# A change to a kernel

A Trainium2 kernel in raw Bass. Each change is traced through the code before it is run; then its result is given, and at the end why.

## The inputs

From the reference program:

~~~python
D_MODEL = 1024
BATCH = 1
SEQ = 512
DEPTH = 2
N_MIXERS = 2
EPS = 1e-6
POOL_WINDOWS = (2, 4, 8, 16)
N_POOL_GROUPS = len(POOL_WINDOWS)
POOL_GROUP_DIM = D_MODEL // N_POOL_GROUPS
HEAD_DIM = 64
N_HEADS = D_MODEL // HEAD_DIM
D_ATTN = N_HEADS * HEAD_DIM
ATTN_PATTERNS = ((128, 1), (512, 4), (2048, 16))
N_ATTN_GROUPS = len(ATTN_PATTERNS)
HEAD_GROUPS = tuple(N_HEADS // N_ATTN_GROUPS + (1 if g < N_HEADS % N_ATTN_GROUPS else 0) for g in range(N_ATTN_GROUPS))
ROPE_THETA = 10000.0
D_FF = -(-8 * D_MODEL // (3 * 256)) * 256
N_POOL_LAYERS = (DEPTH + 1) // 2
N_ATTN_LAYERS = DEPTH // 2
NEG_INF = -1e30
MIX_WIDTH = D_MODEL
SGU_CHUNK = 128
SGU_WIDTH = MIX_WIDTH // 2
SGU_GROUPS = 4
SGU_GROUP_DIM = SGU_WIDTH // SGU_GROUPS
ATT_WIDTH = MIX_WIDTH - SGU_WIDTH
ATT_HEAD_DIM = 64
ATT_HEADS = ATT_WIDTH // ATT_HEAD_DIM
IDX_HEADS = 4
IDX_HEAD_DIM = 64
TOPK_MAX = 256
ROPE_THETA_2 = 500000.0
ROPE_FRACTION = 4
D_FF_2 = 2816
Q_BLOCK = 128
RMS_EPS = 1e-6
def setup_inputs(seed=0):
    out = dict(first_inputs(seed))
    for name, value in second_inputs(seed + 1).items():
        if name != "x":
            out[name + "_2"] = value
    return out
def setup_inputs(seed=0):
    import zlib
    import numpy as np
    out = dict(_drawn_inputs(seed))
    spreads = {}
    factors = {'ada_b_2': 3.999,
     'norm_ffn1_2': 8.0,
     'norm_mix_2': 6.584,
     'sgu_b_2': 8.0,
     'norm_ffn2_2': 8.0,
     'final_norm_2': 2.73}
    for name, (base, spread) in spreads.items():
        noise = np.random.default_rng([zlib.crc32(name.encode()), seed]).standard_normal(out[name].shape)
        drawn = base * np.exp(spread * noise) if base else spread * noise
        out[name] = __import__('jax').numpy.asarray(drawn.astype(out[name].dtype))
    for name, factor in factors.items():
        out[name] = (out[name] * factor).astype(out[name].dtype)
    return out
~~~

## The kernel

This version passes the check below. Parts that the changes do not touch are left out, as marked.

~~~python
from contextlib import ExitStack
import numpy as np
import concourse.bass as bass
from concourse import mybir
P = 128
S = 512
D = 1024
KC = D // P
NB = S // P
DFF = 2816
NF = DFF // P
HD = 64
EPS = 1e-6
NEG = -1e30
TAKEN = -3e38
SLAB = 1024
# ... lines 17 to 23 stand in the diff
ACT = mybir.ActivationFunctionType
ALU = mybir.AluOpType
AX_X = mybir.AxisListType.X
POOL_WINDOWS = (2, 4, 8, 16)
HEAD_GROUPS = ((0, 6), (6, 11), (11, 16))
TOPK = 128
# ... lines 30 to 35 stand in the diff
for _name, _n in (("norm_mix", 16), ("norm_ffn", 16), ("norm_final", 8), ("pool_scale", 8), ("c", 8),
                  ("f1", 16), ("mix2", 16), ("f2", 16), ("final2", 8)):
    VEC_ROWS[_name] = _at
    _at += _n
N_VEC = _at
# ... lines 41 to 81 left out
def two_pi_parts():
    left, parts = 2.0 * np.pi, []
    for bits in (9, 9, 9):
        e = np.floor(np.log2(left))
        step = 2.0 ** (e - bits + 1)
# ... lines 87 to 91 left out
def program(nc, x, norm_mix, norm_ffn, norm_final, pool_w_in, pool_w_group, pool_scale, pool_w_out,
# ... lines 93 to 95 left out
    with ExitStack() as ctx:
# ... lines 97 to 106 left out
        xT = place("xT", [P, KC, S])
# ... lines 108 to 113 left out
        ada_w = place("ada_w", [P, 2, 4, 512])
        ada_acc = place("ada_acc", [P, 512])
# ... lines 116 to 123 left out
        work = place("work", [P, 4, S])
        vec = place("vec", [P, N_VEC])
        adab = place("adab", [P, 2 * N_MOD * KC])
        mod = place("mod", [P, 2 * N_MOD * KC])
# ... lines 128 to 133 left out
        ada_cols = place("ada_cols", [P, S // 32])
# ... lines 135 to 139 left out
        quarter_sum = squares[:, 1, :]
        ada_turned = place("ada_turned", [P, S // 32, 32], at=sq_at)
        rstd_all = sumsq
        act_lo = place("act_lo", [P, NF, S], FR, at=reg)
        act_hi = place("act_hi", [P, NF, S], FR, at=reg + NF * S * 4)
# ... lines 145 to 210 left out
        bank = [ctx.enter_context(nc.psum_tensor(f"bank{i}", [P, S], F32)) for i in range(8)]
# ... lines 212 to 216 left out
        s_xin = [sem(f"x_{half}_columns_loaded") for half in ("first", "last")]
# ... lines 218 to 220 left out
        s_lo = sem("slab_lo_ready")
        s_used = sem("slab_used_by_pe")
        s_x = sem("x_chunk_ready")
        s_sq = sem("square_ready")
# ... lines 225 to 236 left out
        s_alo = sem("act_lo_ready")
        s_adaload = [sem(f"ada_half{h}_loaded") for h in range(2)]
        s_adastep = sem("ada_partial_sum")
        s_adaturn = sem("ada_sum_turned")
        s_adacols = sem("ada_sum_by_quarters")
        s_adamm = sem("ada_reduced")
        s_mod = sem("modulation_ready")
# ... lines 244 to 292 left out
        s_gate = sem("gate_scaled_by_rstd")
        s_up = sem("up_scaled_by_rstd")
        s_wide = sem("rstd_in_sbuf")
# ... lines 296 to 311 left out
        s_mul = sem("gate_times_up_ready")
# ... lines 313 to 315 left out
        def kview(w):
            return w.rearrange("(k p) c -> p k c", p=P)
# ... lines 318 to 331 left out
        N0, R0 = {}, {}
# ... lines 333 to 353 left out
        def order(f):
            return BLOCKED.index(f)
# ... lines 356 to 376 left out
        OUT_BANK = {"pool_out": 4, "out0": 0, "out1": 0, "out2": 0}
# ... lines 378 to 448 left out
        def _(sp):
            def load(r, src, i=0, shape=None, wait=True):
                if r >= RAW and wait:
                    last = r - RAW
                    f = next((f for f in BLOCKED if 4 <= last - R0[f"ffn{f}"] < 44), None)
                    if f is None:
                        sp.wait_ge(s_lo, slab_of(last) + 1 + 4 * i)
                    else:
                        blocks_free(f, (last - R0[f"ffn{f}"]) % 4, (last - R0[f"ffn{f}"]) // 4 - 1)
                dst = raw[:, r % RAW, :].rearrange("p (k c) -> p k c", c=shape)
                return sp.dma_start(dst, src).then_inc(s_load[r % RAW], 16)
            def blocks_free(f, x, b):
                if x in (0, 3):
                    sp.wait_ge(s_lo, N0[f"ffn{f}"] + 4 + (1 if x == 0 else 6) + 7 * b)
                else:
                    sp.wait_ge(s_t, 40 * order(f) + (3 if x == 1 else 4) + 4 * b)
# ... lines 465 to 471 left out
            def load_ffn(f):
                nb = R0[f"ffn{f}"]
                g, u = kview(gate_of[f]), kview(up_of[f])
                if f in BLOCKED:
# ... lines 476 to 481 left out
                    with sp.Fori(0, NF // 2 - 2) as i:
                        for x in range(4):
                            half = x // 2
                            blocks_free(f, x, i)
                            load(nb + 4 + x, (g, u)[x % 2][:, 4 * half:4 * half + 4, bass.ds(i * 256 + 512, 256)], shape=256, wait=False)
# ... lines 487 to 502 left out
            halves = pairs_of(pool_w_out[0], 0, 4)
            load_list("pool_out", [halves[j ^ 1] for j in range(8)], 256)
# ... lines 505 to 508 left out
            for layer in range(2):
# ... lines 510 to 513 left out
                for j, src in enumerate(pairs_of(w, OFF_IQ, 1)):
                    load(nb + j, src, shape=256)
                nk = nb + 2
                sp.wait_ge(s_lo, slab_of(nk - RAW) + 1)
                dst = raw[:, nk % RAW, :].rearrange("p (k c) -> p k c", c=P)
                ikw = kview(w)[:, :, OFF_IK:OFF_IK + HD]
                sp.dma_start(dst[:, :, 0:HD], ikw).then_inc(s_load[nk % RAW], 16)
                sp.dma_start(dst[:, :, HD:HD + IDX_HEADS], kview(w)[:, :, OFF_IW:OFF_IW + IDX_HEADS]).then_inc(s_ik2, 16)
                sp.dma_start(dst[:, :, HD + IDX_HEADS:P], ikw[:, :, IDX_HEADS:HD]).then_inc(s_ik2, 16)
# ... lines 523 to 525 left out
                for j, src in enumerate(rest):
# ... lines 527 to 530 left out
            for b in range(NB):
                sp.wait_ge(s_ynat, b + 1)
                sp.wait_ge(s_ynat2, b + 1)
                sp.dma_start(out[0, b * P:(b + 1) * P, :], y_nat[:, b, :]).then_inc(s_out[b], 16)
            for b in range(NB):
# ... lines 536 to 557 stand in the diff
                        pool.dma_start(a1["masks"][:, (2 + g) * P:(3 + g) * P], masks_c[g, :, 0:P]).then_inc(s_phaseld, 16)
                    return
                l = m - 1
                pool.dma_start(a2["causal"][:], masks_c[3]).then_inc(s_phaseld, 16)
                pool.dma_start(a2["masks"][:, 0, 0:P], masks_c[3, :, 0:P]).then_inc(s_phaseld, 16)
                pool.dma_start(a2["sguw"][:], sgu_w_2[l].rearrange("g t s -> t g s")).then_inc(s_phaseld, 16)
                pool.dma_start(a2["bbc"][:].rearrange("p g t -> p (g t)"),
# ... lines 565 to 573 stand in the diff
                for n in range(nb + POOL_LO[0], nb + POOL_LO[1]):
                    pool.wait_ge(s_hi, n + 1)
                    if n == nb + POOL_LO[0]:
                        pool.wait_ge(s_lo, n)
                    nc.gpsimd.tensor_tensor(w_lo[:, n % SPL, :], raw_slab(n), w_hi[:, n % SPL, :].bitcast(F32),
                                            ALU.subtract).then_inc(s_lo, 1)
            for l in range(2):
                pool.dma_start(brows[0:N_MOD * KC, l, :],
                               ada_b_2[l].rearrange("(k p) -> k p", p=P)).then_inc(s_vecs2, 16)
            for name, v in (("norm_final", norm_final), ("final2", final_norm_2)):
# ... lines 584 to 599 stand in the diff
            pool.wait_ge(s_alo, ACT0[5] + NF)
            pool.dma_start(final_gain, final_norm_2[None, :].to_broadcast([P, D])).then_inc(s_gain, 16)
        PHASE_LD = [64, 64 + 64, 64 + 128]
        @block.scalar
        def _(act):
# ... lines 605 to 609 left out
            def split_hi(nb, i=0):
# ... lines 611 to 614 left out
                for m in (1, 2):
                    if nb == N0[f"proj{m}"] + 2:
                        act.wait_ge(s_ik2, 32 * m)
                if nb >= SPL:
                    act.wait_ge(s_used, nb - SPL + 1 + 4 * i)
                nc.scalar.activation(w_hi[:, nb % SPL, :], raw_slab(nb), ACT.Copy).then_inc(s_hi, 1)
            def square_chunk(q, k):
                if q == 5:
                    total, part, size = work[:, 0, :], work[:, 1 + (k - 1) % 2, :], gain_col("norm_final", k)
                else:
                    act.wait_ge(s_x, 8 * q + k + 1)
                    total, part, size = sumsq[:], sq[:, (k - 1) % 2, :], 1.0
                if k == 0:
                    if q and q != 5:
                        act.wait_ge(s_sd, nth(q - 1))
                    if q == 5:
                        act.wait_ge(s_alo, ACT0[1] + NF)
                    nc.scalar.activation(total, xT[:, 0, :], ACT.Square, scale=size).then_inc(s_sq, 1)
                else:
                    if k >= 3:
                        act.wait_ge(s_sum, sum_count(q, k - 2))
                    nc.scalar.activation(part, xT[:, k, :], ACT.Square, scale=size).then_inc(s_sq, 1)
# ... lines 637 to 639 left out
            def gained_hi(q, k):
                act.wait_ge(s_x, 8 * q + k + 1)
                r = GAIN_ROW[q] + k
                nc.scalar.activation(h_hi[:, k, :], xT[:, k, :], ACT.Identity, scale=vec[:, r:r + 1]).then_inc(s_hhi, 1)
# ... lines 644 to 657 left out
            def norm_tail(q, hname, shift):
# ... lines 659 to 668 left out
                for k in range(KC):
# ... lines 670 to 673 left out
                    else:
                        if k == 0:
                            act.wait_ge(s_mod, 18 if shift < 72 else 36)
                        nc.scalar.activation(h_hi[:, k, :], src, ACT.Identity,
                                             bias=mod[:, shift + k:shift + k + 1]).then_inc(s_hhi, 1)
# ... lines 679 to 685 left out
            def act_his(f, kk):
                m = N0[f"ffn{f}"] + 4 + 63
                act.wait_ge(s_mul, 22 * order(f) + 2 * kk + 2)
                if kk < 3:
                    act.wait_ge(s_lo, m + (1, 4, 6)[kk] + 1)
                else:
                    for c in (2 * kk, 2 * kk + 1):
                        act.wait_ge(s_used, m + (1, 2, 4, 5)[(c - 6) // 4] + 1)
                for c in (2 * kk, 2 * kk + 1):
                    nc.scalar.activation(act_hi[:, c, :], act_f[:, c, :], ACT.Copy).then_inc(s_ahi, 1)
            def blocked_ffn(f):
# ... lines 697 to 699 left out
                def product_hi(p, j, i):
# ... lines 701 to 708 left out
                    if p == 0 and j < 3 and isinstance(i, int) and i == 0:
                        if j == 2:
                            act.wait_ge(s_used, n + 4)
# ... lines 712 to 714 left out
                def sum_hi(x):
# ... lines 716 to 719 left out
                    for k in range(4):
                        add = shift_sums[:, l, which, k:k + 1] if x == 0 else mod[:, shift + 4 + k:shift + 5 + k]
                        nc.scalar.activation(s_tile[:, x, 0, k, :], sum_f[:, x, k, :], ACT.Identity, bias=add).then_inc(s_shi, 1)
                def body(p, i, last=False):
                    m, e, muls = n + 4 + 7 * p, 30 * o + 3 * p, 22 * o + 2 * (p + 1)
                    one = bank[(1 + p) % 2]
                    act.wait_ge(s_used, m + 1 + 14 * i)
                    act.wait_ge(s_mul, muls - 1 + 4 * i)
                    nc.scalar.activation(work[:, 0, :], one[:], ACT.Copy).then_inc(s_evac, 1)
                    product_hi(p, 3, i)
                    if last:
                        act_his(f, 0)
                    act.wait_ge(s_used, m + 2 + 14 * i)
                    act.wait_ge(s_mul, muls + 4 * i)
                    nc.scalar.activation(work[:, 1, :], bank[2][:], ACT.Copy).then_inc(s_evac, 1)
                    product_hi(p, 4, i)
                    act.wait_ge(s_used, m + 3 + 14 * i)
                    nc.scalar.activation(work[:, 2, :], one[:], ACT.Copy).then_inc(s_evac, 1)
                    product_hi(p, 5, i)
                    product_hi(p, 6, i)
                    act.wait_ge(s_comb, e + 1 + 6 * i)
                    nc.scalar.activation(work[:, 0, :], work[:, 0, :], ACT.Silu).then_inc(s_sil, 1)
                    if last:
                        act_his(f, 1)
                        split_hi(n + 74)
                        act_his(f, 2)
                        split_hi(n + 75)
                    else:
                        product_hi(p + 1, 0, i)
                        product_hi(p + 1, 1, i)
                    act.wait_ge(s_used, m + 7 + 14 * i)
                    nc.scalar.activation(work[:, 3, :], one[:], ACT.Silu).then_inc(s_sil, 1)
                    if not last:
                        product_hi(p + 1, 2, i)
# ... lines 754 to 771 left out
            def ffn(f, q_next):
                nb, at, dt, aa = N0[f"ffn{f}"], AT0[f"ffn{f}"], DT0[f"ffn{f}"], ACT0[f]
                def body(i, first=False):
                    split_hi(nb + 2, i)
                    split_hi(nb + 3, i)
                    if first:
                        deviation(2 * f + 1)
                    for c in range(2):
                        if f < 2:
                            act.wait_ge(s_gate, NF * f + c + 1 + 2 * i)
                            nc.scalar.activation(work[:, c, :], work[:, c, :], ACT.Silu).then_inc(s_actT, 1)
                        else:
                            act.wait_ge(s_used, nb + 2 + 4 * i)
                            nc.scalar.activation(work[:, c, :], bank[c][:], ACT.Silu).then_inc(s_actT, 1)
                    split_hi(nb + 4, i)
                    split_hi(nb + 5, i)
                    for c in range(2):
                        act.wait_ge(s_dveT, dt + c + 1 + 2 * i)
                        nc.scalar.activation(act_hi[:, bass.ds(i * 2 + c, 1), :], work[:, 2 + c:3 + c, :], ACT.Copy).then_inc(s_ahi, 1)
# ... lines 791 to 833 left out
            def project(m, groups, bufs):
# ... lines 835 to 845 left out
                for g, (slabs, tiles) in enumerate(groups + [(0, [])]):
# ... lines 847 to 909 left out
                    for kind, idx in tiles:
# ... lines 911 to 919 left out
                        if kind in ROTATED:
                            if kind == "ik":
                                rows = slice(HD, HD + IDX_HEADS)
# ... lines 923 to 928 left out
            def mix(m):
                t = ATT[m]
                u0, b_, nu, nh = t["u0"], a2, t["nu"], t["nh"]
# ... lines 932 to 980 left out
            def dilated_attention():
# ... lines 982 to 993 left out
                def o_out(h):
                    act.wait_ge(s_pv, h + 1)
                    dst = b_["oT"][HD * (h % 2):HD * (h % 2) + HD, h // 2, :]
                    src = bank[4 + h % 2][0:HD, :]
                    if h >= DILATED:
                        dst, src = dst.rearrange("p (j r) -> p j r", r=4), src.rearrange("p (r j) -> p j r", r=4)
# ... lines 1000 to 1119 left out
        def _(dve):
# ... lines 1121 to 1145 left out
            def rstd_columns(q):
                inv = sd4[:, 1, :]
                if q == 5:
                    first = sd4[:, 3, :]
# ... lines 1150 to 1189 left out
            def act_los(f, kk):
                for c in (2 * kk, 2 * kk + 1):
                    dve.wait_ge(s_ahi, ACT0[f] + c + 1)
                    V.tensor_tensor(act_lo[:, c, :], act_f[:, c, :], act_hi[:, c, :].bitcast(F32), ALU.subtract).then_inc(s_alo, 1)
            def blocked_ffn(f):
# ... lines 1195 to 1218 left out
                def product_lo(p, j, i):
# ... lines 1220 to 1222 left out
                    V.tensor_tensor(lo, src, hi.bitcast(F32), ALU.subtract).then_inc(s_lo, 1)
                def sum_lo(x):
# ... lines 1225 to 1228 left out
                    for k in range(4):
                        dve.wait_ge(s_shi, 10 * o + 4 * x + k + 1)
                        add = shift_sums[:, l, which, k:k + 1] if x == 0 else mod[:, shift + 4 + k:shift + 5 + k]
                        V.scalar_tensor_tensor(out=s_tile[:, x, 1, k, :], in0=sum_f[:, x, k, :], scalar=add,
                                               in1=s_tile[:, x, 0, k, :].bitcast(F32), op0=ALU.add, op1=ALU.subtract).then_inc(s_slo, 1)
                def body(p, i, last=False):
                    m, e, b = n + 4 + 7 * p, 30 * o + 3 * p, p + 1
                    one = bank[(1 + p) % 2]
                    sil = 22 * o + 2 * b
                    def add(at, src, j, copied):
                        dve.wait_ge(s_evac, e + copied + 6 * i)
                        dve.wait_ge(s_used, m + j + 1 + 14 * i)
                        V.tensor_tensor(work[:, at, :], work[:, at, :], src[:], ALU.add).then_inc(s_comb, 1)
                    def times(at, other, half):
                        dve.wait_ge(s_sil, sil + half + 1 + 4 * i)
                        dve.wait_ge(s_comb, e + 3 + 6 * i)
                        V.tensor_tensor(act_f[:, bass.ds(i * 4 + 2 * b, 2), 256 * half:256 * half + 256],
                                        work[:, at, :].rearrange("p (c s) -> p c s", c=2),
                                        work[:, other, :].rearrange("p (c s) -> p c s", c=2), ALU.mult).then_inc(s_mul, 1)
                    product_lo(p, 3, i)
                    weight_sum(p, 6, i)
                    product_lo(p, 4, i)
                    if last:
                        act_los(f, 0)
                    product_lo(p, 5, i)
                    add(0, bank[3], 3, 1)
                    product_lo(p, 6, i)
                    add(1, one, 4, 2)
                    if last:
                        act_los(f, 1)
                        split_lo(n + 74)
                    else:
                        weight_sum(p + 1, 1, i)
                        product_lo(p + 1, 0, i)
                    add(2, bank[2], 5, 3)
                    times(0, 2, 0)
                    if last:
                        act_los(f, 2)
                        split_lo(n + 75)
                    else:
                        product_lo(p + 1, 1, i)
                        weight_sum(p + 1, 2, i)
                        product_lo(p + 1, 2, i)
                        weight_sum(p + 1, 4, i)
                    times(3, 1, 1)
# ... lines 1274 to 1276 left out
                V.tensor_tensor(sum_f[:, 0], block(0, 256), block(4, 256), ALU.add).then_inc(s_ssum, 1)
# ... lines 1278 to 1289 left out
                for c in range(2):
                    dve.wait_ge(s_sil, 22 * o + c + 1)
                    dve.wait_ge(s_used, n + 4)
                    V.tensor_tensor(act_f[:, c, :], work[:, c, :], bank[2 + c][:], ALU.mult).then_inc(s_mul, 1)
# ... lines 1294 to 1297 left out
                with dve.Fori(0, 4) as i:
                    body(0, i)
                    body(1, i)
                body(0, 4)
# ... lines 1302 to 1310 stand in the diff
                        if k:
                            dve.wait_ge(s_adastep, 8 * done + k + 8 * i)
                        w = ada_w[:, half, j, :]
                        if k == 0:
                            ins = V.tensor_scalar(ada_acc[:], w, cact[:, 0:1], None, ALU.mult)
                        else:
# ... lines 1317 to 1326 stand in the diff
                        dve.wait_ge(s_spread, 2 * f + 2)
                        V.tensor_copy(rstd_all[:], bank[6][:]).then_inc(s_wide, 1)
                        dve.wait_ge(s_wide, f + 1)
                    if f < 2:
                        for c in range(2):
# ... lines 1332 to 1343 stand in the diff
                    if f < 2:
                        for c in range(2):
                            dve.wait_ge(s_used, nb + 4 + 4 * i)
                            V.tensor_tensor(work[:, 2 + c, :], bank[2 + c][:], rstd_all[:], ALU.mult).then_inc(s_up, 1)
                    for c in range(2):
                        dve.wait_ge(s_actT, at + c + 1 + 2 * i)
                        if f < 2:
                            dve.wait_ge(s_up, NF * f + c + 1 + 2 * i)
                            V.tensor_tensor(work[:, 2 + c, :], work[:, 2 + c, :], work[:, c, :], ALU.mult).then_inc(s_dveT, 1)
# ... lines 1353 to 1392 stand in the diff
                    else:
                        dve.wait_ge(s_used, nb + 44 + 11 * (half + 1))
                for s in range(22):
                    if f in BLOCKED and s + 3 < NF // 2:
# ... lines 1397 to 1408 stand in the diff
                            gained_lo(q_next, s - 12)
                if q_next is None:
                    dve.wait_ge(s_gain, 16)
                    for b in range(NB):
# ... lines 1413 to 1427 left out
            def modulation_gains(l):
                m = 72 * l
                dve.wait_ge(s_mod, 18 * (l + 1))
                for n, (vecname, sc) in enumerate((("f1", 8), ("mix2", 32), ("f2", 56))):
                    r = VEC_ROWS[vecname] + 8 * l
                    ins = V.scalar_tensor_tensor(out=coefs[:, l, n, :], in0=mod[:, m + sc:m + sc + 8], scalar=1.0,
                                                 in1=vec[:, r:r + 8], op0=ALU.add, op1=ALU.mult)
                    if l == 0 and n == 0:
                        link(ins)
                        V.tensor_tensor(coefs[:, 0, 0, :], coefs[:, 0, 0, :], gain("norm_final"), ALU.mult)
                for n, s in enumerate((0, 48)):
                    V.tensor_tensor(shift_sums[:, l, n, :], mod[:, m + s:m + s + 4], mod[:, m + s + 4:m + s + 8], ALU.add)
                V.tensor_scalar(coefs[:, l, 3, :], mod[:, m + 16:m + 24], 0.5, None, ALU.mult)
                link(V.tensor_scalar(coefs[:, l, 4, :], mod[:, m + 64:m + 72], 0.5, None, ALU.mult))
            def out_phase(name, q_next, gate):
                nb, dt = N0[name], DT0[name]
                for j in range(4):
# ... lines 1445 to 1447 left out
                    for c in (2 * j, 2 * j + 1):
                        dve.wait_ge(s_used, nb + 2 * j + 2)
# ... lines 1450 to 1479 left out
            def project(m, groups, bufs):
# ... lines 1481 to 1484 left out
                def scaled_values(tiles, masks=0):
                    first = post[0]
                    post[0] += len(tiles)
                    for n, (_, idx) in enumerate(tiles):
                        dve.wait_ge(s_postmm, first + n + 1)
                        if idx >= 2:
                            dve.wait_ge(s_post, first + n - 1)
# ... lines 1492 to 1527 left out
                        link(V.tensor_tensor(bufs["turned"][:], aux[:], bufs["cos"][:, 1, :], ALU.mult))
                        V.tensor_tensor(rot, rot, bufs["turned"][:], ALU.add).then_inc(s_rot, 1)
# ... lines 1530 to 1555 left out
                staged, taken, rotated, first = [0], [0], [0], 0
# ... lines 1557 to 1634 left out
            def sgu(m, bufs, g):
                dve.wait_ge(s_sgumm, 4 * (m - 1) + g + 1)
                dve.wait_ge(s_actT, AT0[f"proj{m}"] + TILE_U + g + 1)
                dst = work[:, g, :]
# ... lines 1639 to 1657 left out
            def mix(m, gate):
                t = ATT[m]
                u0, bufs, nu, nh = t["u0"], a2, t["nu"], t["nh"]
# ... lines 1661 to 1749 left out
            def dilated_attention():
# ... lines 1751 to 1802 left out
                for g, (lo, hi) in enumerate(HEAD_GROUPS):
                    last = V.tensor_tensor(coef[:, :, lo:hi], coef[:, :, lo:hi],
# ... lines 1805 to 1852 left out
            def gain(name, l=0):
                r = VEC_ROWS[name] + 8 * l
                return vec[:, r:r + 8]
            def window(j, n):
# ... lines 1857 to 1860 left out
                for step in range(g + 1):
                    sh, dst = 2 ** step, winA[:, step % 2, :]
# ... lines 1863 to 1927 left out
        def _(pe):
            T = nc.tensor
# ... lines 1930 to 1939 left out
            def first_pair(nb, banks, mh, ml, hi_ready, lo_ready, between=None):
                def both(k, parts):
                    hi, lo = slab(nb + k // 4, 256)
                    for c in range(2):
                        at = slice(c * P, (c + 1) * P)
                        dst, wh, wl = bank[banks[c]][:], hi[:, k % 4, at], lo[:, k % 4, at]
# ... lines 1946 to 1952 left out
                for k in range(KC + 1):
                    if k < KC:
                        if k % 4 == 0:
                            pe.wait_ge(s_lo, nb + k // 4 + 1)
# ... lines 1957 to 1963 left out
            def half_pair(nb, half, banks, mh, ml, ready=None, i=0, midway=None):
                hi, lo = slab(nb + half, 256)
                pe.wait_ge(s_lo, nb + half + 1 + 4 * i)
                order = [(c, j) for c in range(2) for j in range(4)]
                if ready is not None:
                    order = [(c, j) for j in range(4) for c in range(2)]
# ... lines 1970 to 1977 left out
                ins.then_inc(s_used, 1)
# ... lines 1979 to 2009 left out
            def mean(q):
                pe.wait_ge(s_x, 8 * (4 if q == 5 else q) + 4)
# ... lines 2012 to 2017 left out
            def blocked_ffn(f, hname):
# ... lines 2019 to 2026 left out
                def product(p, j, i):
                    m, e, b = n + 4 + 7 * p + j, 30 * o + 3 * p, p + 1
                    one = bank[(1 + p) % 2]
                    dst = (one, bank[2], one, bank[3], one, bank[2], one)[j]
                    pe.wait_ge(s_lo, m + 1 + 14 * i)
                    if j == 0:
                        pe.wait_ge(s_sil, 22 * o + 2 * b - 1 + 4 * i)
                    elif j == 1:
                        pe.wait_ge(s_mul, 22 * o + 2 * b - 1 + 4 * i)
                    elif j == 3:
                        pe.wait_ge(s_mul, 22 * o + 2 * b + 4 * i)
                    elif j == 6:
# ... lines 2039 to 2041 left out
                    if isinstance(i, int) and i == 0 and p == 0 and j in (1, 2, 4, 5):
                        pe.wait_ge(s_slo, 10 * o + {1: 4, 2: 8, 4: 9, 5: 10}[j])
                    hi, lo = (t.rearrange("p (k c) -> p k c", c=256) for t in product_slab(f, j))
                    mh, ml = moving(j)
                    for c in range(2):
                        at = slice(c * P, (c + 1) * P)
                        out_c = dst[:, c * 256:(c + 1) * 256]
                        for k in range(4):
                            T.matmul(out_c, hi[:, k, at], mh[:, k, :], start=j in (0, 1, 3) and c == 0 and k == 0, stop=False,
                                     skip_group_check=True)
                            T.matmul(out_c, hi[:, k, at], ml[:, k, :], start=False, stop=False, skip_group_check=True)
                            ins = T.matmul(out_c, lo[:, k, at], mh[:, k, :], start=False, stop=k == 3, skip_group_check=True)
                    ins.then_inc(s_used, 1)
# ... lines 2055 to 2060 left out
                with pe.Fori(1, 4) as i:
                    for p in range(2):
                        for j in range(7):
                            product(p, j, i)
                for p in range(2):
                    for j in range(7):
# ... lines 2067 to 2074 stand in the diff
                    q = 2 * f + 1
                    if first and f < 2:
                        pe.wait_ge(s_x, 8 * q + 6)
                    if first:
                        first_pair(nb, (0, 1), h_hi, h_lo, H0[hname], H0[hname])
                    else:
                        pair(nb, (0, 1), h_hi, h_lo, None, i)
                    if not first:
                        pe.wait_ge(s_dveT, dt + 2 * i)
                    if first and f < 2:
                        square_sums(q)
                        half_pair(nb + 2, 0, (2, 3), h_hi, h_lo, None, i)
                        spread(q)
                        half_pair(nb + 2, 1, (2, 3), h_hi, h_lo, None, i)
# ... lines 2089 to 2126 stand in the diff
                            ins = mm3(dst, hi[:, j, c * P:(c + 1) * P],
                                      lo[:, j, c * P:(c + 1) * P], mh, ml, kk == 0 and j == 0, signal and j == 1)
                        if signal and c < 3:
# ... lines 2130 to 2139 stand in the diff
                            for c in range(4):
                                ins = T.transpose(bank[4 + b][:, c * P:(c + 1) * P], xT[:, c, b * P:(b + 1) * P], ident)
                            ins.then_inc(s_first, 1)
                    down(half, 9)
                    down(half, 10, signal=True)
            def out_phase(name, mh, ml, ready, free, between=None):
                nb, dt = N0[name], DT0[name]
                for s, v in free:
                    pe.wait_ge(s, v)
                for j in range(4):
                    if j >= 2:
                        pe.wait_ge(s_x, free_x[name] + 2 * (j - 1))
                    first = OUT_BANK[name] + 2 * (j % 2)
                    if j == 0 and between is not None:
                        first_pair(nb, (first, first + 1), mh, ml, H0["attn0"], H0["attn0"], between)
                    else:
                        pair(nb + 2 * j, (first, first + 1), mh, ml, ready if j == 0 else None)
            free_x = {"pool_out": 8, "out0": 24, "out1": 56, "out2": 80}
            def project(m, groups, bufs, hname):
                nb, at = N0[f"proj{m}"], AT0[f"proj{m}"]
# ... lines 2160 to 2163 left out
                counts, turned = [], []
                def posts(tiles):
                    for kind, idx, tile in tiles:
# ... lines 2167 to 2174 left out
                        elif j >= 2:
# ... lines 2176 to 2200 left out
                for g, (slabs, tiles) in enumerate(groups):
                    if g >= 2:
                        pe.wait_ge(s_actT, at + counts[g - 2])
                        pe.wait_ge(s_dveT2, RO0[m] + turned[g - 2])
                    if m and g == 0:
                        first_pair(n, (0, 1), h_hi, h_lo, H0[hname], H0[hname])
                    elif slabs == 2:
                        for half in range(2):
                            if m == 0 and g < 2 and half == 0:
                                pe.wait_ge(s_x, 8 * 2 + 6 + 2 * g)
# ... lines 2211 to 2219 left out
                    else:
                        hi, lo = slab(n, P)
                        pe.wait_ge(s_lo, n + 1)
# ... lines 2223 to 2225 left out
                        ins.then_inc(s_used, 1)
# ... lines 2227 to 2237 left out
                    if m and g == 2:
                        pe.wait_ge(s_iwT, m)
                        rows = slice(HD, HD + IDX_HEADS)
# ... lines 2241 to 2299 left out
            def mix(m):
                t = ATT[m]
                u0, bufs, nu, nh = t["u0"], a2, t["nu"], t["nh"]
# ... lines 2303 to 2383 left out
            def dilated_attention():
                nh, bufs, n_steps = 16, a1, len(A0)
                pe.wait_ge(s_actT, AT0["out0"])
                def values(h):
# ... lines 2388 to 2398 left out
                    for k in (0, 2, 1, 3):
                        v = slice(k * P + HD * (h % 2), k * P + HD * (h % 2) + HD)
                        if h < DILATED:
                            dst, pt, fresh = slice(k * P, min(k + 2, NB) * P), slice(2 * k * P, min(2 * k + 2, 7) * P), k == 0
                        else:
                            dst, pt, fresh = slice(k * P, (k + 1) * P), slice(k * P, (k + 1) * P), True
# ... lines 2405 to 2540 left out
~~~

## The check

Each version is built for the chip and then run in the instruction-level simulator with its race detector on. The run must end, and the outputs must be finite and agree with the reference within bounds. A version can fail by a data race, a semaphore race, a deadlock, NaN or inf, wrong values, a read of memory that it has not written, or a refusal by the build. The simulator fills memory that was never written with NaN and refuses most reads of bytes that still belong to an earlier tile.

## Change 1, to the kernel above

~~~diff
--- before.py
+++ after.py
@@ -17,7 +17,7 @@
 RAW = 4
 SPL = 2
 POOL_LO = (10, 23)
-BLOCKED = (4, 5)
+BLOCKED = (2, 3, 4, 5)
 F32 = mybir.dt.float32
 FR = mybir.dt.float32r
 I32 = mybir.dt.int32
@@ -30,6 +30,9 @@
 SGU_GROUPS = 4
 IDX_HEADS = 4
 N_MOD = 9
+ADA_GATE_UP = {0: 0, 1: 15}
+ADA_DOWN = {0: range(10, 15), 1: range(25, 30), 2: range(30, 32), 3: range(32, 36)}
+ADA_UNITS = 2 * N_MOD
 OFF_U, OFF_VA, OFF_Q, OFF_K, OFF_V, OFF_IQ, OFF_IK, OFF_IW = 0, 512, 1024, 1536, 2048, 2560, 2816, 2880
 VEC_ROWS = {}
 _at = 0
@@ -536,22 +539,21 @@
                 sp.wait_ge(s_out[b], 16)
         @block.gpsimd
         def _(pool):
-            def ada_loads(f):
-                w = kview(ada_w_2[f // 2])
-                def halves(i, first=False):
+            def ada_loads(u0, u1):
+                def halves(u, i=0):
+                    w = kview(ada_w_2[u // ADA_UNITS])
                     for half in range(2):
-                        if not first:
-                            pool.wait_ge(s_adastep, 8 * (N_MOD * f - 1) + 4 * half + 4 + 8 * i)
-                        pool.dma_start(ada_w[:, half], w[:, 4 * half:4 * half + 4, bass.ds(i * 512 + (f % 2) * N_MOD * 512, 512)])\
+                        if u:
+                            pool.wait_ge(s_adastep, 8 * (u - 1) + 4 * half + 4 + 8 * i)
+                        pool.dma_start(ada_w[:, half], w[:, 4 * half:4 * half + 4, bass.ds(i * 512 + u % ADA_UNITS * 512, 512)])\
                             .then_inc(s_adaload[half], 16)
-                if f == 0:
-                    halves(0, True)
-                with pool.Fori(1 if f == 0 else 0, N_MOD) as i:
-                    halves(i)
+                halves(u0)
+                with pool.Fori(0, u1 - u0 - 1) as i:
+                    halves(u0 + 1, i)
             def mix_tables(m):
                 pool.wait_ge(s_used, N0[f"proj{m}"])
                 if m == 0:
-                    pool.wait_ge(s_adastep, 8 * N_MOD)
+                    pool.wait_ge(s_adastep, 8 * ADA_GATE_UP[1])
                     pool.dma_start(a1["cos"][:], rope_c.rearrange("p (n s) -> p n s", s=S)).then_inc(s_phaseld, 16)
                     pool.dma_start(a1["masks"][:, 0:3 * P], masks_c[0, :, 0:3 * P]).then_inc(s_phaseld, 16)
                     for g in (1, 2):
@@ -565,9 +567,9 @@
                                sgu_b_2[l].rearrange("g t -> (g t)")[None, :].to_broadcast([P, 4 * P]))\
                     .then_inc(s_phaseld, 16)
             def positions(m):
-                pool.wait_ge(s_adastep, 8 * N_MOD * (m + 2))
-                if 2 * m in BLOCKED:
-                    pool.wait_ge(s_used, N0[f"ffn{2 * m}"] + 74)
+                pool.wait_ge(s_used, N0[f"ffn{2 * m}"] + 74)
+                if m == 1:
+                    pool.wait_ge(s_adastep, 8 * ADA_DOWN[3][0])
                 pool.dma_start(side["ang"][:, 3, :].bitcast(I32), positions_2[0:1, :].to_broadcast([P, S])).then_inc(s_pos, 16)
             def project_lo(m):
                 nb = N0[f"proj{m}"]
@@ -584,16 +586,19 @@
                 r = VEC_ROWS[name]
                 pool.dma_start(vrows[r:r + KC, :], v.rearrange("(k p) -> k p", p=P)).then_inc(s_vecs2, 16)
             pool.wait_ge(s_win, 8)
-            ada_loads(0)
+            ada_loads(0, ADA_GATE_UP[1])
             mix_tables(0)
             pool.wait_ge(s_pv, ATT[1]["p0"])
-            ada_loads(1)
-            ada_loads(2)
+            ada_loads(ADA_GATE_UP[1], ADA_UNITS)
+            ada_loads(ADA_UNITS, ADA_DOWN[2][0])
+            pool.wait_ge(s_used, N0["ffn2"] + 74)
+            ada_loads(ADA_DOWN[2][0], ADA_DOWN[3][0])
             positions(1)
             mix_tables(1)
             project_lo(1)
             pool.wait_ge(s_pv, ATT[2]["p0"])
-            ada_loads(3)
+            pool.wait_ge(s_used, N0["ffn3"] + 74)
+            ada_loads(ADA_DOWN[3][0], 2 * ADA_UNITS)
             positions(2)
             mix_tables(2)
             project_lo(2)
@@ -1302,9 +1307,7 @@
                 body(1, 4, True)
             def ffn(f, q_next, gate):
                 nb, at, dt, aa = N0[f"ffn{f}"], AT0[f"ffn{f}"], DT0[f"ffn{f}"], ACT0[f]
-                late = 1 if f < 2 else 0
-                done = N_MOD * f - late
-                def ada_half(i, half):
+                def ada_half(done, half, i=0):
                     dve.wait_ge(s_adaload[half], 16 * (done + 1) + 16 * i)
                     for j in range(4):
                         k = 4 * half + j
@@ -1317,10 +1320,37 @@
                             ins = V.scalar_tensor_tensor(out=ada_acc[:], in0=w, scalar=cact[:, k:k + 1], in1=ada_acc[:],
                                                          op0=ALU.mult, op1=ALU.add)
                         ins.then_inc(s_adastep, 1)
+                def ada_sum(done, i=0):
+                    dve.wait_ge(s_adastep, 8 * done + 8 + 8 * i)
+                    V.transpose(ada_turned[:].rearrange("p b r -> p (b r)"), ada_acc[:]).then_inc(s_adaturn, 1)
+                    dve.wait_ge(s_adaturn, done + 1 + i)
+                    V.tensor_reduce(ada_cols[:], ada_turned[:], AX_X, ALU.add).then_inc(s_adacols, 1)
+                def ada_out(done, src, i=0):
+                    dve.wait_ge(s_adamm, done + 1 + i)
+                    for r in range(4):
+                        rows = slice(32 * r, 32 * r + 32)
+                        ins = V.tensor_tensor(mod[rows, bass.ds(i * 4 + 4 * done, 4)],
+                                              src[rows, 0:S // 32].rearrange("p (j r) -> p r j", r=4)[:, r, :],
+                                              adab[rows, bass.ds(i * 4 + 4 * done, 4)], ALU.add)
+                    ins.then_inc(s_mod, 1)
+                def ada_in_down(s):
+                    for n, u in enumerate(ADA_DOWN.get(f, ())):
+                        first = (1, 5, 9, 12, 16)[n] if len(ADA_DOWN[f]) > 4 else (1, 5, 12, 16)[n]
+                        half = int(first >= 9)
+                        if s == first + (3 if first == 9 else 4):
+                            ada_out(u, bank[4 if half else 0])
+                    for n, u in enumerate(ADA_DOWN.get(f, ())):
+                        first = (1, 5, 9, 12, 16)[n] if len(ADA_DOWN[f]) > 4 else (1, 5, 12, 16)[n]
+                        if s == first:
+                            ada_half(u, 0)
+                        if s == first + 1:
+                            ada_half(u, 1)
+                            ada_sum(u)
                 def body(i, ada, first=False):
+                    done = ADA_GATE_UP.get(f, 0) - 1
                     split_lo(nb + 2, i)
                     if ada:
-                        ada_half(i, 0)
+                        ada_half(done, 0, i)
                     split_lo(nb + 3, i)
                     if first:
                         rstd_columns(2 * f + 1)
@@ -1332,12 +1362,8 @@
                             dve.wait_ge(s_used, nb + 2 + 4 * i)
                             V.tensor_tensor(work[:, c, :], bank[c][:], rstd_all[:], ALU.mult).then_inc(s_gate, 1)
                     if ada:
-                        ada_half(i, 1)
-                    if ada:
-                        dve.wait_ge(s_adastep, 8 * done + 8 + 8 * i)
-                        V.transpose(ada_turned[:].rearrange("p b r -> p (b r)"), ada_acc[:]).then_inc(s_adaturn, 1)
-                        dve.wait_ge(s_adaturn, done + 1 + i)
-                        V.tensor_reduce(ada_cols[:], ada_turned[:], AX_X, ALU.add).then_inc(s_adacols, 1)
+                        ada_half(done, 1, i)
+                        ada_sum(done, i)
                     split_lo(nb + 4, i)
                     split_lo(nb + 5, i)
                     dve.wait_ge(s_alo, aa + 2 * i)
@@ -1353,40 +1379,21 @@
                         else:
                             dve.wait_ge(s_used, nb + 4 + 4 * i)
                             V.tensor_tensor(work[:, 2 + c, :], work[:, c, :], bank[2 + c][:], ALU.mult).then_inc(s_dveT, 1)
+                    if ada:
+                        ada_out(done, bank[7], i)
                     for c in range(2):
                         dve.wait_ge(s_ahi, aa + c + 1 + 2 * i)
                         V.tensor_tensor(act_lo[:, bass.ds(i * 2 + c, 1), :], work[:, 2 + c:3 + c, :],
                                         act_hi[:, bass.ds(i * 2 + c, 1), :].bitcast(F32), ALU.subtract).then_inc(s_alo, 1)
-                    if ada:
-                        dve.wait_ge(s_adamm, done + 1 + i)
-                        for r in range(4):
-                            rows = slice(32 * r, 32 * r + 32)
-                            ins = V.tensor_tensor(mod[rows, bass.ds(i * 4 + 4 * done, 4)],
-                                                  bank[5][rows, 0:S // 32].rearrange("p (j r) -> p r j", r=4)[:, r, :],
-                                                  adab[rows, bass.ds(i * 4 + 4 * done, 4)], ALU.add)
-                        ins.then_inc(s_mod, 1)
-                if f < 4:
-                    if f < 2:
-                        body(0, False, True)
-                    with dve.Fori(late, N_MOD + late) as i:
-                        body(i, True)
-                    with dve.Fori(N_MOD + late, NF // 2) as i:
-                        body(i, False)
-                elif f in BLOCKED:
+                if f in BLOCKED:
                     blocked_ffn(f)
                     nb += 30
                 else:
-                    with dve.Fori(0, NF // 2) as i:
-                        body(i, False)
+                    body(0, False, True)
+                    with dve.Fori(1, NF // 2) as i:
+                        body(i, True)
                 if f == 1:
                     modulation_gains(0)
-                if f == 2:
-                    dve.wait_ge(s_wide, 3)
-                    for k in range(KC):
-                        V.scalar_tensor_tensor(out=xT[:, k, :], in0=xT[:, k, :], scalar=gain("norm_final")[:, k:k + 1],
-                                               in1=rstd_all[:], op0=ALU.mult, op1=ALU.mult).then_inc(s_x, 1)
-                if f == 3:
-                    modulation_gains(1)
                 def down_done(half, c):
                     if c < 3:
                         dve.wait_ge(s_down, 6 * f + 3 * half + c + 1)
@@ -1397,12 +1404,20 @@
                         act_los(f, s + 3)
                     if s < 21:
                         split_lo(nb + 44 + s + 2)
+                    if f == 2 and 7 <= s < 11:
+                        dve.wait_ge(s_wide, 3)
+                        for k in (2 * s - 14, 2 * s - 13):
+                            V.scalar_tensor_tensor(out=xT[:, k, :], in0=xT[:, k, :], scalar=gain("norm_final")[:, k:k + 1],
+                                                   in1=rstd_all[:], op0=ALU.mult, op1=ALU.mult).then_inc(s_x, 1)
                     if f in (2, 4) and 15 <= s < 20:
                         rope_tables(f // 2, s - 15)
                     if 11 <= s < 15:
                         c = s - 11
                         down_done(0, c)
                         residual(c, bank[4 + c][:], gate)
+                    ada_in_down(s)
+                    if f == 3 and s == 20:
+                        modulation_gains(1)
                     if 12 <= s < 16 and q_next is not None:
                         add_square(q_next, s - 12)
                         if q_next in SCALED_AFTER:
@@ -2067,8 +2082,12 @@
                         product(p, j, 4)
             def ffn(f, hname):
                 nb, at, dt, aa = N0[f"ffn{f}"], AT0[f"ffn{f}"], DT0[f"ffn{f}"], ACT0[f]
-                late = 1 if f < 2 else 0
-                done = N_MOD * f - late
+                done = ADA_GATE_UP.get(f, 0) - 1
+                def ada_matmul(u, dst, i=0):
+                    pe.wait_ge(s_adacols, u + 1 + i)
+                    if u > 0 or not isinstance(i, int):
+                        pe.wait_ge(s_mod, u + i)
+                    T.matmul(dst[:, 0:S // 32], quarter_sum[:], ada_cols[:], start=True, stop=True).then_inc(s_adamm, 1)
                 def body(i, ada, first=False):
                     if not first:
                         pe.wait_ge(s_actT, at + 2 * i)
@@ -2089,38 +2108,31 @@
                     else:
                         pair(nb + 2, (2, 3), h_hi, h_lo, None, i)
                     if ada:
-                        pe.wait_ge(s_adacols, done + 1 + i)
-                        if f or not isinstance(i, int):
-                            pe.wait_ge(s_mod, done + i)
-                        T.matmul(bank[5][:, 0:S // 32], quarter_sum[:], ada_cols[:], start=True, stop=True).then_inc(s_adamm, 1)
+                        if isinstance(i, int):
+                            ada_matmul(done + i, bank[7])
+                        else:
+                            ada_matmul(done, bank[7], i)
                 if f in BLOCKED:
                     blocked_ffn(f, hname)
                     nb += 30
                 else:
-                    body(0, 1 < f < 4, True)
-                if f == 0:
+                    body(0, False, True)
                     body(1, True)
-                if f in BLOCKED:
-                    pass
-                elif f < 4:
-                    with pe.Fori(2 if f == 0 else 1, N_MOD + late) as i:
+                    with pe.Fori(2, NF // 2) as i:
                         body(i, True)
-                    with pe.Fori(N_MOD + late, NF // 2) as i:
-                        body(i, False)
-                else:
-                    with pe.Fori(1, NF // 2) as i:
-                        body(i, False)
-                def down(half, kk, i=0, loop=False, signal=False):
+                def down(half, kk, i=0, loop=False, signal=False, step=2):
                     n = nb + 44 + 11 * half + kk
                     hi, lo = slab(n, 512)
-                    pe.wait_ge(s_lo, n + 1 + 2 * i)
+                    pe.wait_ge(s_lo, n + 1 + step * i)
                     if half == 0:
-                        pe.wait_ge(s_alo, aa + 2 * kk + 2 + 4 * i)
+                        pe.wait_ge(s_alo, aa + 2 * kk + 2 + 2 * step * i)
                     for c in range(4):
+                        if f < 2 and half == 0 and kk == 0 and c == 3:
+                            pe.wait_ge(s_mod, ADA_DOWN[f][0])
                         for j in range(2):
                             k = 2 * kk + j
                             if loop:
-                                mh, ml = act_hi[:, bass.ds(i * 4 + k, 1), :], act_lo[:, bass.ds(i * 4 + k, 1), :]
+                                mh, ml = act_hi[:, bass.ds(i * 2 * step + k, 1), :], act_lo[:, bass.ds(i * 2 * step + k, 1), :]
                             else:
                                 mh, ml = act_hi[:, k:k + 1, :], act_lo[:, k:k + 1, :]
                             dst = bank[(4 if half == 0 else 0) + c][:].rearrange("p (o s) -> p o s", o=1)
@@ -2130,10 +2142,28 @@
                             ins.then_inc(s_down, 1)
                     ins.then_inc(s_used, 1)
                 for half in range(2):
+                    units = list(ADA_DOWN.get(f, ()))
+                    if half and len(units) > 2:
+                        pe.wait_ge(s_mod, units[1] + 1)
                     down(half, 0)
-                    with pe.Fori(0, 4) as i:
-                        down(half, 1, i, True)
-                        down(half, 2, i, True)
+                    if half and len(units) > 2:
+                        pe.wait_ge(s_x, 8 * (2, 4, 6, 8)[f] + 1)
+                        if len(units) > 4:
+                            ada_matmul(units[2], bank[4])
+                    if half == 0 and units:
+                        if f in BLOCKED:
+                            pe.wait_ge(s_mul, 22 * order(f) + 22)
+                        else:
+                            pe.wait_ge(s_gate, NF * (f + 1))
+                    if units[2 * half:]:
+                        with pe.Fori(0, 2) as i:
+                            for kk in range(1, 5):
+                                down(half, kk, i, True, step=4)
+                            ada_matmul(units[-2 * half], bank[4 * half], i)
+                    else:
+                        with pe.Fori(0, 4) as i:
+                            down(half, 1, i, True)
+                            down(half, 2, i, True)
                     if f == 5 and half == 1:
                         pe.wait_ge(s_x, 8 * 11 + 4)
                         for b in range(NB):
~~~

### Trace

**1. Hunks in order.**
- BLOCKED grows to (2, 3, 4, 5), so `order(f)` now runs 0..3.
- ADA_* tables are added. Units 0..9 and 15..24 sit in gate/up of f=0,1. Units 10..14, 25..29, 30..31 and 32..35 sit in the down phases of f=0..3.
- `ada_loads(u0, u1)` replaces `ada_loads(f)`; it touches `ada_w`, `s_adaload`, `s_adastep`.
- The waits of `mix_tables` and `positions`, and the Pool call order, change.
- DVE: `ada_half`, `ada_sum`, `ada_out`, `ada_in_down` use `ada_acc`, `ada_turned`, `ada_cols`, `mod` and banks 7, 0, 4. `body` is used only for f<2.
- The norm_final scaling of xT moves to s=7..10 of f=2. `modulation_gains(1)` moves to s=20 of f=3.
- PE: `ada_matmul` targets bank 7, 0 or 4. `down` gets `step`, and new waits stand between the halves.

**2. Unit count and gate/up.** `done = ADA_GATE_UP.get(f, 0) - 1` is -1 for f=0 and 14 for f=1. DVE trips i=1..10 give units 0..9 and 15..24. On PE, `body(1)` gives `ada_matmul(0, bank[7])`, which skips the mod wait, and the Fori from 2 gives units 1..9. For f=1 the first is unit 15, with `s_mod >= 15`, met by units 0..14. Bank 7 is then written by down half 0 at c=3. `pe.wait_ge(s_mod, ADA_DOWN[f][0])` waits for 10 or 25, the count after the last bank 7 read, which closes it.

**3. Pool loads.** `ada_loads(0, 15)` does unit 0 unguarded. Unit 1 then waits `s_adastep` 4 and 8. The last, unit 14, waits 108 and 112. `ada_loads(15, 18)` starts with 8*14+4, and its Fori makes two trips. `ada_loads(18, 30)` selects layer 1 by `u // 18`. `mix_tables(0)` waits 120, reached in f=0's down at s=17. `positions(1)` waits 256, reached at s=6 of f=2, before `rope_tables` at s=15. Units 32..35 load after slab 74 of ffn3, and DVE first needs them in down of f=3. No cycle appears.

**4. Down trips, half 0.** PE runs kk=0, then 1..4, unit A, 5..8, unit B, 9, 10. With step=4 the slab waits are n+1+4i and the activation waits 2kk+2+8i, matching `i * 2 * step + k`. DVE sums A at s=2 and reads it at s=5, then sums B at s=6 and reads it at s=9. PE's matmul for B waits for A's `s_mod`. `ada_cols` is rewritten at s=6, after the `s_adamm` wait at s=5. Could the slab splits block this? At s=5 slab 7 needs slab 5 used; PE reaches slab 5 after unit A, which needs only the s=2 sum. No deadlock.

**5. Bank 0 before half 0's units.** For f<2 the gate reads end at `s_gate` 22 or 44, and PE waits that. For blocked f, two initial products plus ten bodies of two give 22, so the `s_mul` wait is the right total. The last use of bank 0 feeds the last Silu, hence product 22. Closed.

**6. Half 1, f=0, 1 and 3.** Before `down(1, 0)` PE waits `s_mod, units[1] + 1`: 12, 27 or 34, after the bank 0 read at s=9. Bank 4 is taken after `s_x` 17, 33 or 65, the first residual chunk at s=11. With five units, the third is summed at s=10 and read at s=12. Units four and five are summed at s=13 and 17, and read at s=16 and 20. `units[-2]` with i=0,1 selects them. With four units `units[-2]` is 34, also right. The s=20 read precedes `modulation_gains(1)`, whose wait is 36.

**7. Half 1, f=2.** `units` is [30, 31]. The guard is `if half and len(units) > 2`, false for a length of 2, so PE makes no `s_mod` wait. Unit 31's matmul put its result in `bank[0]` after kk=8 of half 0. DVE reads it in `ada_out(31, bank[0])` at s=5+4=9. `down(1, 0)` writes banks 0..3, bank 0 first. Does anything else order it after that read?
- Its only other wait is `s_lo, n + 1` with n=nb+55.
- That slab is split by `split_lo(nb + 44 + s + 2)` at s=9, which stands before the xT scaling and before `ada_in_down(9)`.
- The `s_alo` wait belongs to half 0 only.
- Slabs 9 and 10 need still earlier splits.
- PE's next wait that implies the read is slab 12's, at kk=1, after bank 0 has been written.

So the increment PE waits for precedes the DVE read, and PE may overwrite bank 0 while DVE reads it. The likely timing favours DVE, because PE still has slab 10 to do, but no semaphore orders the pair. The Trainium skill's PSUM page says a TensorE write against a VectorE read in one bank and quadrant must be semaphore-guarded, and that otherwise it is a collision. This one stays open as a fault.

**8. `ada_turned` in half 1.** It is placed at `sq_at`, 2 KiB wide. `sq` holds the ACT squares of the next norm. DVE calls `ada_sum` at s=13 for f=0 before `add_square(q_next, 1)`, while ACT may write `sq[:, 0]` as soon as `s_x` shows chunk 1, at s=12. If `sq` lies at `sq_at`, nothing printed orders the two writes. The placement of `sq` is left out, so this is only a second possible race, and of the same kind.

**9. Moved xT scaling.** At s=7..10 chunks 0..7 raise `s_x` 41..48, before the residual at s=11 adds 49. `square_chunk(6, 0)` waits 49, and only then overwrites `sumsq`, which is `rstd_all`. The scaling's reads of `rstd_all` are earlier on the same DVE queue. The writers of `s_wide` 3 are left out. Values look right.

**10. Blocked f=2, 3.** `shift_sums` for l=0 is written in `modulation_gains(0)` during f=1, before its readers. The o-scaled counts (30, 22, 10, 40) shift uniformly with `order`. Parts of the count tables are left out.

**11. Weighing.** No deadlock or wrong index shows. The missing order on bank 0 in f=2 is present on every schedule, while the numbers themselves would probably come out right. A possible `sq` overlap would give the same class earlier. The forecast is a data race: PE's `down(1, 0)` against DVE's `ada_out(31)`.

Verdict before the run: it fails with a data race (chance of passing: 10 in 100).

### Result

The version failed with a data race.

~~~text
RaceCondition: Single-core race (core 0)
WRITE(ada_turned_75) without proper synchronization with prior op WRITE(sq_58) which is Activation instruction #184, but this WRITE is only synchronized with Activation instructions through #183.
Prior Instruction I-1511 : ACT Activation wait:S[x_chunk_ready]>=18 out=[dt.float32@sq_58_set:[[1024, 128], [1, 512]]] in=[dt.float32@xT_49_set+512:[[4096, 128], [1, 512]], 0, 1, 0] func=ActivationFunctionType.Square  update:S[square_ready]++1
Current Instruction I-5469 : DVE StreamTranspose wait:S[ada_partial_sum]>=112 out=[dt.float32@ada_turned_75_set:[[512, 128], [1, 512]]] in=[dt.float32@ada_acc_56_set:[[512, 128], [1, 512]]]  update:S[ada_sum_turned]++1
~~~

## Trying a fix

Step 8 found this: `ada_partial_sum` 112 marks unit 13's `ada_sum` at s=13, and `x_chunk_ready` 18 the square into `sq[:, 0]`. Units 28 and 34 repeat it. A repair needs `add_square(q_next, 1)` first. Step 7's bank 0 fault needs its own wait.

~~~diff
--- before.py
+++ after.py
@@ -1416,11 +1416,11 @@
                         down_done(0, c)
                         residual(c, bank[4 + c][:], gate)
-                    ada_in_down(s)
-                    if f == 3 and s == 20:
-                        modulation_gains(1)
                     if 12 <= s < 16 and q_next is not None:
                         add_square(q_next, s - 12)
                         if q_next in SCALED_AFTER:
                             gained_lo(q_next, s - 12)
+                    ada_in_down(s)
+                    if f == 3 and s == 20:
+                        modulation_gains(1)
                 if q_next is None:
                     dve.wait_ge(s_gain, 16)
@@ -2144,5 +2144,5 @@
                 for half in range(2):
                     units = list(ADA_DOWN.get(f, ()))
-                    if half and len(units) > 2:
+                    if half and units:
                         pe.wait_ge(s_mod, units[1] + 1)
                     down(half, 0)
~~~

At s=13 `add_square` likely waits for the chunk 1 square before `ada_sum` runs. Chunk 3's square reuses that half only after the residual at s=14, later on DVE's queue. PE needs this sum only after slab 15, so no cycle appears. For f=2 the new wait is 32, reached at s=9 before slab 11 is multiplied. Counts stay unchanged. Left-out aliases of `sq`, or the next phase's first use of bank 4, may hide another race, but passing is likelier. Chance of passing: 69 in 100.

The patched version failed with a data race.

~~~text
PsumBankConflict: PSUM bank conflict (core 0): PE WRITE(bank4) and the earlier DVE READ(bank4) both use PSUM bank 4, partitions 0-31, and nothing orders them: the earlier instruction is DVE instruction #1241 and engine PE is only synchronized with DVE instructions through #1239. Two engines may not access one 2048-byte PSUM bank within the same 32-partition quadrant at the same time, reads included and whether or not their bytes overlap (here partitions 0-31 on DVE and 0-127 on PE): the bank is one single-ported RAM per partition and the hardware does not arbitrate. On trn2 the NEFF runs to completion and NRT reports TRAINIUM_NC_ERROR_TYPE_PSUM_COLLISION (NRT_EXEC_COMPLETED_WITH_ERR, code 1004), a colliding read can return corrupted data and a colliding Activation or DVE write is mostly dropped; measured for every pairing of a PE write, an Activation read or write and a DVE read or write in one block, clean across quadrants and across banks. Order the two with a semaphore wait, or put them on different banks. (neuron-cc's scheduler fences such pairs, in a pass concourse does not run;
~~~

### A second try, on top of the first

The run shows that the `sq` race is gone and no longer hides a fault on bank 4. DVE #1241 reads bank 4 on partitions 0-31 only, which is how `ada_out` starts, with `r` at 0. PE knows DVE through #1239. That fits the end of a down phase: #1239 likely is the split of slab 21 at s=19, #1240 that of slab 22, and #1241 the last unit's `ada_out` at s=20. PE passes slab 21 and likely starts the next norm's or phase's write in left-out lines. Earlier units are covered by the `s_mod` wait in the next `ada_matmul`; the last, 14, 29 or 35, has none in its down phase. The change put it in bank 4 without one. A repair has to supply `s_mod` 15, 30 or 36 before PE leaves half 1, which covers whichever write comes next.

~~~diff
--- before.py
+++ after.py
@@ -2173,4 +2173,6 @@
                     down(half, 9)
                     down(half, 10, signal=True)
+                    if half and units:
+                        pe.wait_ge(s_mod, units[-1] + 1)
             def out_phase(name, mh, ml, ready, free, between=None):
                 nb, dt = N0[name], DT0[name]
~~~

The wait stands after slab 21, so DVE can reach s=20: its split of slab 22 needs only slab 20 used, and the last unit's matmul is already issued. Its targets are 15, 30 and 36; f=2 repeats 32, already met. No cycle or count change appears. The later phases have not yet been run, so another left-out use of a bank or of shared space could still show, which keeps the odds moderate. Chance of passing: 74 in 100.

The patched version passed the check.

The check passes: the reported `sq` and bank 4 races are gone. It ran the bank 0 wait only beside other hunks, so that wait is not proven alone, and the patched version was not run on a chip. The fix cures by order and keeps each unit in the phase that the change gave it; within a DVE step, `ada_in_down` now follows `add_square`. It gives up PE work that could overlap the last `ada_out`; in f=2 the last wait repeats 32. The tries guessed `add_square`'s wait and PE's bank 4 write from left-out lines. The second also called for more than the rule does: the `s_mod` wait could stand anywhere between slab 20 and PE's next write of bank 4.

## Why change 1 failed

Where two tiles are placed on the same bytes, a write of one needs an order against every read and write of the other; the first message reports two writes without one. Before the change the transpose ran only in gate/up trips (for f=0 and 1 after `rstd_columns`), not beside the down-phase residuals that free the next norm's squares. The down phases of f=0, 1 and 3 brought it there.

The runs then showed a second fault, with its own rule: two engines may not use one PSUM bank in the same quadrant without an order, reads included. Each unit's `ada_out` in bank 4 is followed by a matmul of the same down phase that waits `s_mod`, except the last unit's, after which PE moves on. The message does not name `ada_out`; that #1241 is the last unit's read is inferred from its partitions and the count, and the patch whose one new wait orders that read passed. Before the change these units ran in gate/up on bank 5, and no modulation sum stood at the end of a down phase.

The Trainium skill's architecture page calls unsynchronised access to one memory a real hazard, so a chip could lose a square or a partial sum. The second message says that a colliding read can return corrupted data. Neither was tried on a chip.

The trace in hindsight. The forecast of a data race was right, but its leading cause was not the one reported. Step 8 had the real pair, and step 11 ranked it below bank 0, calling it "A possible `sq` overlap", though it noted that it comes earlier. Step 8 rested on the left-out placement of `sq`.

Step 7's bank 0 gap in f=2 is sound in the printed code, but no run shows it by itself; the patched version closes it with `if half and units`, which waits for 31+1 = 32. Step 6 followed the last unit to its read at s=20 and did not ask what PE may write in bank 4 before that read. The second run reported that kind of conflict.

To carry over. When work that uses scratch aliased to another buffer moves to a new phase, check every engine that reads or writes that buffer there, and find what orders each access before the scratch write or after the scratch's last read. Do the same for the last read of a borrowed PSUM bank: a chain of waits covers each unit by its successor, and the last has none.
